# Start-up schedule on the tensor engine: order and PSUM banks of the x transposes and modulation rows, warm-up matmuls, and split passes for the first three input projections

A Trainium2 kernel in raw Bass, reviewed for correctness before it was run.

## The reference

~~~python
import math
import jax, jax.numpy as jnp
from jax import lax
import numpy as np
D_MODEL = 1024
BATCH = 1
SEQ = 512
DEPTH = 1
HEAD_DIM = 64
SB_HEADS = 8
SB_WIDTH = SB_HEADS * HEAD_DIM
RW_HEADS = 8
RW_WIDTH = RW_HEADS * HEAD_DIM
DECAY_LORA = 64
ICLR_LORA = 64
GATE_LORA = 160
N_BRANCHES = 2
SHIFT_WIDTH = 3 * RW_WIDTH + DECAY_LORA + ICLR_LORA + GATE_LORA
IN_COLS = 3 * SB_WIDTH + SHIFT_WIDTH + N_BRANCHES * D_MODEL
N_GROUPS = 4
EXPERTS_PER_GROUP = 8
N_EXPERTS = N_GROUPS * EXPERTS_PER_GROUP
TOP_K_IN_GROUP = 2
D_EXPERT = 512
Q_BLOCK = 128
NORM_EPS = 1e-6
GN_EPS = 64e-5
L2_EPS = 1e-12
kernel_name = 'hybrid_stickbreak_rwkv7_hmoe_block'
def rmsnorm(x, g):
    xf = x.astype(jnp.float32)
    inv = lax.rsqrt(jnp.mean(xf * xf, axis=-1, keepdims=True) + NORM_EPS)
    return (xf * inv).astype(x.dtype) * g
def stick_breaking_attention(q, k, v):
    seq_len = q.shape[2]
    scale = 1.0 / math.sqrt(q.shape[-1])
    outs = []
    for i in range(seq_len // Q_BLOCK):
        q0 = i * Q_BLOCK
        n_keys = q0 + Q_BLOCK
        qb = q[:, :, q0:n_keys].astype(jnp.float32)
        kb = k[:, :, :n_keys].astype(jnp.float32)
        vb = v[:, :, :n_keys].astype(jnp.float32)
        z = jnp.einsum('bhqd,bhkd->bhqk', qb, kb) * scale
        t_idx = q0 + jnp.arange(Q_BLOCK)[:, None]
        s_idx = jnp.arange(n_keys)[None, :]
        strict = s_idx < t_idx
        log_keep = jnp.where(strict, jax.nn.log_sigmoid(-z), 0.0)
        later = lax.cumsum(log_keep, axis=3, reverse=True) - log_keep
        att = jnp.where(strict, jnp.exp(jax.nn.log_sigmoid(z) + later), 0.0)
        outs.append(jnp.einsum('bhqk,bhkd->bhqd', att, vb).astype(v.dtype))
    return jnp.concatenate(outs, axis=2)
def token_shift(p, mu):
    prev = jnp.pad(p[:, :-1], ((0, 0), (1, 0), (0, 0)))
    return p + mu * (prev - p)
def rwkv7_time_mix(cols, shift_mu, w0, w_decay_up, a0, w_iclr_up, w_gate_up, k_k, k_a, r_k, lnx_w, lnx_b):
    b, s, _ = cols.shape
    xs = token_shift(cols, shift_mu)
    r, k, v, wd, ad, gd = jnp.split(
        xs, [RW_WIDTH, 2 * RW_WIDTH, 3 * RW_WIDTH, 3 * RW_WIDTH + DECAY_LORA,
             3 * RW_WIDTH + DECAY_LORA + ICLR_LORA], axis=-1)
    w = -jax.nn.softplus(-(w0 + jnp.tanh(wd) @ w_decay_up)) - 0.5
    decay = jnp.exp(-jnp.exp(w.astype(jnp.float32)))
    a = jax.nn.sigmoid(a0 + ad @ w_iclr_up)
    g = jax.nn.sigmoid(gd) @ w_gate_up
    kk = k * k_k
    k = k * (1.0 + (a - 1.0) * k_a)
    def heads(t):
        return t.astype(jnp.float32).reshape(b, s, RW_HEADS, HEAD_DIM)
    r_h, k_h, v_h, a_h, kk_h, dec_h = heads(r), heads(k), heads(v), heads(a), heads(kk), heads(decay)
    kk_h = kk_h / jnp.maximum(jnp.sqrt(jnp.sum(kk_h * kk_h, axis=-1, keepdims=True)), L2_EPS)
    vec_a = -kk_h
    vec_b = kk_h * a_h
    def step(state, inp):
        r_t, dec_t, k_t, v_t, a_t, b_t = inp
        sa = jnp.einsum('bhvk,bhk->bhv', state, a_t)
        state = (state * dec_t[:, :, None, :] + sa[..., None] * b_t[:, :, None, :]
                 + v_t[..., None] * k_t[:, :, None, :])
        return state, jnp.einsum('bhvk,bhk->bhv', state, r_t)
    tm = lambda t: jnp.moveaxis(t, 1, 0)
    state0 = jnp.zeros((b, RW_HEADS, HEAD_DIM, HEAD_DIM), jnp.float32)
    _, y = lax.scan(step, state0, (tm(r_h), tm(dec_h), tm(k_h), tm(v_h), tm(vec_a), tm(vec_b)))
    y = jnp.moveaxis(y, 0, 1)
    mean = jnp.mean(y, axis=-1, keepdims=True)
    var = jnp.mean(jnp.square(y - mean), axis=-1, keepdims=True)
    yn = ((y - mean) * lax.rsqrt(var + GN_EPS)).reshape(b, s, RW_WIDTH)
    yn = yn * lnx_w.astype(jnp.float32) + lnx_b.astype(jnp.float32)
    bonus = jnp.sum(r_h * k_h * r_k.astype(jnp.float32), axis=-1, keepdims=True) * v_h
    out = (yn + bonus.reshape(b, s, RW_WIDTH)) * g.astype(jnp.float32)
    return out.astype(cols.dtype)
def hybrid_mixer(h, w_in, gate_bias, shift_mu, w0, w_decay_up, a0, w_iclr_up, w_gate_up,
                 k_k, k_a, r_k, lnx_w, lnx_b, w_o_sb, w_o_rw, w_out):
    b, s, _ = h.shape
    p = h @ w_in
    q, k, v, rw_cols, gate_logits = jnp.split(
        p, [SB_WIDTH, 2 * SB_WIDTH, 3 * SB_WIDTH, 3 * SB_WIDTH + SHIFT_WIDTH], axis=-1)
    to_bhsd = lambda t: t.reshape(b, s, SB_HEADS, HEAD_DIM).transpose(0, 2, 1, 3)
    y_sb = stick_breaking_attention(to_bhsd(q), to_bhsd(k), to_bhsd(v))
    y_sb = y_sb.transpose(0, 2, 1, 3).reshape(b, s, SB_WIDTH)
    y_rw = rwkv7_time_mix(rw_cols, shift_mu, w0, w_decay_up, a0, w_iclr_up, w_gate_up,
                          k_k, k_a, r_k, lnx_w, lnx_b)
    gates = jax.nn.sigmoid(gate_logits + gate_bias)
    g_sb, g_rw = jnp.split(gates, 2, axis=-1)
    merged = g_sb * (y_sb @ w_o_sb) + g_rw * (y_rw @ w_o_rw)
    return merged @ w_out
def hierarchical_moe(h, w_group, w_router, w_up1, w_up3, w_down):
    b, s, d = h.shape
    t = h.reshape(b * s, d)
    n = t.shape[0]
    group_logits = (t @ w_group).astype(jnp.float32)
    group_prob = jax.nn.softmax(group_logits, axis=-1)
    group_sel = jnp.argmax(group_logits, axis=-1)
    group_w = jnp.max(group_prob, axis=-1, keepdims=True)
    expert_logits = (t @ w_router).astype(jnp.float32).reshape(n, N_GROUPS, EXPERTS_PER_GROUP)
    in_group = jnp.einsum('nge,ng->ne', expert_logits, jax.nn.one_hot(group_sel, N_GROUPS, dtype=jnp.float32))
    top_p, top_i = lax.top_k(jax.nn.softmax(in_group, axis=-1), TOP_K_IN_GROUP)
    top_p = top_p / jnp.sum(top_p, axis=-1, keepdims=True)
    expert_ids = group_sel[:, None] * EXPERTS_PER_GROUP + top_i
    combine = jnp.sum(jax.nn.one_hot(expert_ids, N_EXPERTS, dtype=jnp.float32)
                      * (group_w * top_p)[..., None], axis=1).astype(t.dtype)
    y = jnp.zeros_like(t)
    for e in range(N_EXPERTS):
        hid = jax.nn.silu(t @ w_up1[e]) * (t @ w_up3[e])
        y = y + combine[:, e:e + 1] * (hid @ w_down[e])
    return y.reshape(b, s, d)
def setup_inputs(seed: int = 0) -> dict:
    key = jax.random.key(seed)
    ks = jax.random.split(key, 32)
    f32 = jnp.float32
    L = DEPTH
    def nrm(k, shape, scale):
        return jax.random.normal(k, shape, f32) * scale
    return {
        'x': nrm(ks[0], (BATCH, SEQ, D_MODEL), 1.0),
        'c': nrm(ks[1], (BATCH, D_MODEL), 1.0),
        'w_mod': nrm(ks[2], (L, D_MODEL, 6 * D_MODEL), 0.5 * D_MODEL ** -0.5),
        'b_mod': nrm(ks[3], (L, 6 * D_MODEL), 0.01),
        'norm_gains': 1.0 + nrm(ks[4], (L, 4, D_MODEL), 0.02),
        'w_in': nrm(ks[5], (L, D_MODEL, IN_COLS), D_MODEL ** -0.5),
        'gate_bias': nrm(ks[6], (L, N_BRANCHES * D_MODEL), 0.01),
        'shift_mu': jax.random.uniform(ks[7], (L, SHIFT_WIDTH), f32),
        'w0': nrm(ks[8], (L, RW_WIDTH), 0.5),
        'w_decay_up': nrm(ks[9], (L, DECAY_LORA, RW_WIDTH), 0.5 * DECAY_LORA ** -0.5),
        'a0': nrm(ks[10], (L, RW_WIDTH), 0.1),
        'w_iclr_up': nrm(ks[11], (L, ICLR_LORA, RW_WIDTH), ICLR_LORA ** -0.5),
        'w_gate_up': nrm(ks[12], (L, GATE_LORA, RW_WIDTH), GATE_LORA ** -0.5),
        'k_k': 0.85 + nrm(ks[13], (L, RW_WIDTH), 0.05),
        'k_a': 1.0 + nrm(ks[14], (L, RW_WIDTH), 0.05),
        'r_k': nrm(ks[15], (L, RW_HEADS, HEAD_DIM), 0.1),
        'lnx_w': 1.0 + nrm(ks[16], (L, RW_WIDTH), 0.02),
        'lnx_b': nrm(ks[17], (L, RW_WIDTH), 0.01),
        'w_o_sb': nrm(ks[18], (L, SB_WIDTH, D_MODEL), SB_WIDTH ** -0.5),
        'w_o_rw': nrm(ks[19], (L, RW_WIDTH, D_MODEL), RW_WIDTH ** -0.5),
        'w_out': nrm(ks[20], (L, D_MODEL, D_MODEL), D_MODEL ** -0.5),
        'w_group': nrm(ks[21], (L, D_MODEL, N_GROUPS), D_MODEL ** -0.5),
        'w_router': nrm(ks[22], (L, D_MODEL, N_EXPERTS), D_MODEL ** -0.5),
        'w_up1': nrm(ks[23], (L, N_EXPERTS, D_MODEL, D_EXPERT), D_MODEL ** -0.5),
        'w_up3': nrm(ks[24], (L, N_EXPERTS, D_MODEL, D_EXPERT), D_MODEL ** -0.5),
        'w_down': nrm(ks[25], (L, N_EXPERTS, D_EXPERT, D_MODEL), D_EXPERT ** -0.5),
    }
def reference(x, c, w_mod, b_mod, norm_gains, w_in, gate_bias, shift_mu, w0, w_decay_up, a0,
              w_iclr_up, w_gate_up, k_k, k_a, r_k, lnx_w, lnx_b, w_o_sb, w_o_rw, w_out,
              w_group, w_router, w_up1, w_up3, w_down):
    for l in range(DEPTH):
        mod = jax.nn.silu(c) @ w_mod[l] + b_mod[l]
        sh1, sc1, gt1, sh2, sc2, gt2 = [m[:, None, :] for m in jnp.split(mod, 6, axis=-1)]
        h = rmsnorm(x, norm_gains[l, 0]) * (1.0 + sc1) + sh1
        y = hybrid_mixer(h, w_in[l], gate_bias[l], shift_mu[l], w0[l], w_decay_up[l], a0[l],
                         w_iclr_up[l], w_gate_up[l], k_k[l], k_a[l], r_k[l], lnx_w[l], lnx_b[l],
                         w_o_sb[l], w_o_rw[l], w_out[l])
        x = x + gt1 * rmsnorm(y, norm_gains[l, 1])
        h = rmsnorm(x, norm_gains[l, 2]) * (1.0 + sc2) + sh2
        y = hierarchical_moe(h, w_group[l], w_router[l], w_up1[l], w_up3[l], w_down[l])
        x = x + gt2 * rmsnorm(y, norm_gains[l, 3])
    return x
_drawn_inputs = setup_inputs
def setup_inputs(seed=0):
    import zlib
    import numpy as np
    out = dict(_drawn_inputs(seed))
    spreads = {}
    factors = {'gate_bias': 7.372, 'k_k': 4.407, 'lnx_w': 3.122, 'lnx_b': 8.0}
    for name, (base, spread) in spreads.items():
        noise = np.random.default_rng([zlib.crc32(name.encode()), seed]).standard_normal(out[name].shape)
        drawn = base * np.exp(spread * noise) if base else spread * noise
        out[name] = __import__('jax').numpy.asarray(drawn.astype(out[name].dtype))
    for name, factor in factors.items():
        out[name] = (out[name] * factor).astype(out[name].dtype)
    return out
~~~

## The kernel before

This version passed the check below.

Parts that the change does not touch are left out, as marked.

~~~python
from contextlib import ExitStack
import numpy as np
import concourse.bass as bass
from concourse import mybir
F32 = mybir.dt.float32
F32R = mybir.dt.float32r
I32 = mybir.dt.int32
ALU = mybir.AluOpType
ACT = mybir.ActivationFunctionType
AX = mybir.AxisListType.X
P = 128
T = 512
D = 1024
KD = D // P
NT = T // P
W = 512
FT = W // P
HD = 64
NH = 8
C = 64
NCH = T // C
E = 32
EG = 8
NG = 4
CAP = 64
NSET = 3
LOOPED = 30
MAXO = 18
LAST = LOOPED + MAXO
MAXB = LAST + E - LOOPED
NOWHERE = 4096
DECAY = float(np.exp(-0.5))
BIG = 1e30
COL_Q, COL_K, COL_V = 0, W, 2 * W
COL_RW = 3 * W
COL_LORA = COL_RW + 3 * W
N_LORA = 288
COL_GATE = COL_LORA + N_LORA
OFF = [0, 512, 1024, 896]
WID = [T - P * j for j in range(NT)]
ZW = 1280
# ... lines 42 to 44 left out
CONST = {}
# ... lines 46 to 49 left out
NCONST = _at
NEARLY = CONST["ntri"][0]
_rows = [("mu", 15), ("w0", 4), ("a0", 4), ("kk", 4), ("ka", 4), ("rk", 4), ("lnw", 4), ("lnb", 4), ("gb", 16),
         ("bl", 32), ("gl", 24)]
NROW = sum(w for _, w in _rows)
_pw = _rows + [("c", 8), ("bmod", 16), ("g0", 8), ("silc", 8), ("omka", 4), ("A1", 8), ("SH1", 8), ("ss", 16), ("rs", 16),
               ("modc", 32)]
PAR = {}
# ... lines 58 to 61 left out
NPAR = _at
# ... lines 63 to 91 left out
def build(nc, x, c, w_mod, b_mod, gains, w_in, gate_bias, shift_mu, w0, w_decay_up, a0, w_iclr_up, w_gate_up,
# ... lines 93 to 95 left out
    with ctx:
        def sb(name, shape, dt=F32):
            return ctx.enter_context(nc.sbuf_tensor(name, shape, dt))
        def sem(name):
            return ctx.enter_context(nc.semaphore(name))
        h2_dram = nc.dram_tensor("h2_rows", [T, D], F32, kind="Internal").ap()
        mod_dram = nc.dram_tensor("late_rows", [4, D], F32, kind="Internal").ap()
# ... lines 103 to 105 left out
        with (nc.sbuf_tensor("results", [P, D], F32R) as yo, nc.sbuf_tensor("key_rows", [P, 2, T], F32) as key_rows,
              nc.sbuf_tensor("key_diagonals", [P, 2, NT, P], F32) as key_diag):
            pass
        with nc.sbuf_tensor("h2_tiles", [P, 2, D], F32) as h2tok:
            pass
        h_lo_first = sb("h_lower_first", [P, 6, T], F32R)
        with (nc.sbuf_tensor("w_upper", [P, 3, KD, P], F32R) as w_hi, nc.sbuf_tensor("h_lower_last", [P, 2, T], F32R) as h_lo_last,
              nc.sbuf_tensor("w_lower1", [P, 4096], F32R) as w_lo1, nc.sbuf_tensor("w_lower2", [P, 4096], F32R) as w_lo2,
              nc.sbuf_tensor("between0", [P, 6 * 2048], F32), nc.sbuf_tensor("wo1_lower", [P, KD, T], F32R) as wo1_lower,
              nc.sbuf_tensor("between1", [P, 7 * 2048], F32), nc.sbuf_tensor("h_upper", [P, KD, T], F32R) as h_hi):
            pass
        with nc.sbuf_tensor("m_lower", [P, KD, T], F32R) as m_lower:
            pass
        with (nc.sbuf_tensor("over0", [P, 4096], F32), nc.sbuf_tensor("wo0_lower", [P, KD, 512], F32R) as wo0_lower,
              nc.sbuf_tensor("over1", [P, 4096 + 1024], F32), nc.sbuf_tensor("m_upper0", [P, 2, 512], F32R) as m_upper0,
              nc.sbuf_tensor("beside_rows", [P, 2048], F32), nc.sbuf_tensor("m_upper2", [P, 4, 512], F32R) as m_upper2,
              nc.sbuf_tensor("over2", [P, 6 * 2048], F32), nc.sbuf_tensor("wo0_upper0", [P, 4, 512], F32R) as wo0_upper0,
              nc.sbuf_tensor("over3", [P, 2048], F32), nc.sbuf_tensor("wo0_upper1", [P, 4, 512], F32R) as wo0_upper1,
              nc.sbuf_tensor("over4", [P, 2048], F32), nc.sbuf_tensor("m_upper1", [P, 2, 512], F32R) as m_upper1,
              nc.sbuf_tensor("over5", [P, 3072], F32), nc.sbuf_tensor("wo1_upper", [P, KD, 512], F32R) as wo1_upper):
            pass
        with (nc.sbuf_tensor("on0", [P, 3 * 4096 + 2048], F32), nc.sbuf_tensor("orw_upper0", [P, 2, D], F32R) as orw_upper0,
              nc.sbuf_tensor("on1", [P, 6 * 2048], F32), nc.sbuf_tensor("orw_upper1", [P, 2, D], F32R) as orw_upper1,
              nc.sbuf_tensor("on2", [P, 2048], F32), nc.sbuf_tensor("y_lower", [P, FT, T], F32R) as y_lo,
              nc.sbuf_tensor("on3", [P, 3 * 2048], F32), nc.sbuf_tensor("orw_lower1", [P, 2, D], F32R) as orw_lower1):
            pass
        ring = sb("ring", [P, 3, 4096])
        with nc.sbuf_tensor("under_gates", [P, 2 * 2048], F32), nc.sbuf_tensor("gate_upper", [P, 2, KD, P], F32R) as gate_hi:
            pass
        with nc.sbuf_tensor("below", [P, 10 * 2048], F32), nc.sbuf_tensor("sp_parts", [P, 4, ZW], F32R) as sp_parts:
            pass
        with nc.sbuf_tensor("under_back", [P, 12 * 2048 + 512], F32), nc.sbuf_tensor("back", [P, NSET, T], F32R) as back:
# ... lines 138 to 142 left out
        PC = sb("PC", [P, FT * NCH])
        ST = sb("ST", [P, 2, FT * HD])
        SDZ = sb("SDZ", [P, 2, FT * HD])
# ... lines 146 to 152 left out
        ps = ctx.enter_context(nc.psum_tensor("ps", [P, 8, 512], F32))
# ... lines 154 to 177 left out
        AR = S(s_AR, 2).rearrange("p (f c a t) -> p f c a t", f=FT, c=NCH, a=2)
# ... lines 179 to 265 left out
        N_RW = len(proj_tiles)
        proj_tiles += [(name, P * f, P) for name in ("AQ", "AK") for f in range(FT)]
        N_UNITS = len(proj_tiles) + KD // 2
# ... lines 269 to 300 left out
        w_now_ready, back_step = sem("w_now_ready"), sem("back_step")
        back_done, back_added, yo_upper, x1_back = (sem(n) for n in (
            "back_done", "back_added", "yo_upper", "x1_back"))
        hg_done, hg_ready, up_done, sil_ready, hid_ready, ht_done, ht_ready, down_done, yo_ready = (sem(n) for n in (
            "hg_done", "hg_ready", "up_done", "sil_ready", "hid_ready", "ht_done", "ht_ready", "down_done", "yo_ready"))
        hrow_in = [sem(f"hrow_in{u}") for u in range(NSET)]
        UP_BANK, DOWN_BANK = 2, 3
        BACK_BANK, FIN_BANK = (4, 6, 4, 6), (4, 6, 0, 2)
        SUMMED_BY_PE = (0, 3)
        fin_ss, fin_sum, fin_row, fin_rstd, first_ready, fin_ready = (sem(n) for n in (
            "fin_ss", "fin_sum", "fin_row", "fin_rstd", "first_ready", "fin_ready"))
        out_stored = sem("out_stored")
        N_SMALL = 1
        FILL_ATT = 5
        X_BANK = (0, 1, 2, 3, 4, 3, 5, 6)
        LATE_BANK = (2, 3, 4, 5, 2, 3, 2, 3)
        GRAM_FILL = (1, 2)
        GR_PART = 6
        GN_BANK = (0, 1, 6, 7, 4, 5, 6, 7)
        HP_BANK = (0, 1, 6, 7)
        wv = w_in.rearrange("o (k p) n -> p (o k) n", k=KD)
        mv = w_mod.rearrange("o (p k) n -> p (o k) n", k=KD)
        def win(a, n):
            return wv[:, :, a:a + n], KD * n
        mod = [(mv[:, :, 512 * j:512 * j + 512], 4096) for j in range(12)]
        wo = w_out.rearrange("o (k p) n -> p (o k) n", p=P)
        gate_q = [win(COL_GATE + 256 * j, 256) for j in range(8)]
        gate_e = [win(COL_GATE + P * n, P) for n in range(KD)]
        EARLY = (0, 2, 1, 3)
        chunk_table = [("MOD0", *mod[0], 0), ("MOD2", *mod[2], 2), ("LORA", *win(COL_LORA, N_LORA), 1), ("MOD1", *mod[1], 5),
                       ("MOD3", *mod[3], 6), ("CK", *win(COL_RW + W, W), 2), ("MOD4", *mod[4], 6),
# ... lines 332 to 351 left out
        GATE_HALVES = 2 * KD
        N_GATED = N_UNITS + KD
        W_ROUNDED, W_SPLIT, H_SPLIT, H_ROUNDED = N_UNITS + GATE_HALVES, N_GATED + GATE_HALVES + FT, KD // 2 + FT, KD + 1 + FT
# ... lines 355 to 378 left out
        def unit(n):
# ... lines 380 to 383 left out
            return name, slice(0, KD), slice(a, a + w)
        def upper(n):
            if n >= len(proj_tiles):
                return w_hi[:, n % 3, :, :].rearrange("p k n -> p (k n)").rearrange("p (k n) -> p k n", k=2)
            return w_hi[:, n % 3, :, 0:proj_tiles[n][2]]
        def lower(n):
            name, ks, cols = unit(n)
            i = chunk_names.index(name)
# ... lines 392 to 528 left out
        def _(pool):
            for k in range(0, KD, 2):
                pool.wait_ge(h_rounded, k + 1)
                nc.gpsimd.tensor_tensor(h_lo[k], h_first[:, k, :], h_hi[:, k, :].bitcast(F32), ALU.subtract).then_inc(h_split[0], 1)
            def diag(buf, ready):
                for j in range(NT):
# ... lines 535 to 549 left out
            def gate_lower(i):
                hi, lo, whole_ = gate_half(i)
                pool.wait_ge(w_rounded, N_UNITS + i + 1)
                nc.gpsimd.tensor_tensor(lo, whole_, hi.bitcast(F32), ALU.subtract).then_inc(w_split, 1)
            pool.wait_ge(w_split, N_GATED + 2)
            for i in range(2, GATE_HALVES - 2):
                gate_lower(i)
            pool.wait_ge(orw_in, 32)
            pool.wait_ge(st_done, NCH - 1)
            for k in range(FT):
# ... lines 560 to 564 left out
                whole_k = orw[k // 2][:, k % 2, :]
                nc.gpsimd.tensor_copy(orw_hi[k], whole_k).then_inc(h_split[0], 1)
                pool.wait_ge(h_split[0], KD // 2 + k + 1)
                nc.gpsimd.tensor_tensor(orw_lo[k], whole_k, orw_hi[k].bitcast(F32), ALU.subtract).then_inc(w_split, 1)
            def output_weight_lower(half, k):
                pool.wait_ge(w_rounded, W_ROUNDED + KD * half + k + 1)
                nc.gpsimd.tensor_tensor(wo_lo[half][k], chunk(("WO1", "WO0")[half], KD)[:, k, :], wo_hi[half][k].bitcast(F32), ALU.subtract).then_inc(w_split, 1)
            for k in range(KD):
                output_weight_lower(0, k)
# ... lines 574 to 583 left out
            def gather_rows(u, index):
                nc.gpsimd.indirect_dma_start(
                    out=hrow[u], out_offset=None, in_=h2_dram.rearrange("t (j n) -> (t j) n", j=2),
                    in_offset=bass.IndirectOffsetOnAxis(ap=index, axis=0), bounds_check=2 * T - 1, oob_is_err=False).then_inc(hrow_in[u], 16)
            for u in range(1, NSET):
                gather_rows(u, idx_i[:, u:u + 1])
# ... lines 590 to 614 left out
        def _(act):
# ... lines 616 to 620 left out
            A = nc.scalar.activation
# ... lines 622 to 647 left out
            A(V("rs", 8, 4), V("ss", 0, 4), ACT.Exp, scale=-0.5).then_inc(rstd0, 1)
            act.wait_ge(mod_done, 1)
            def weight_upper(n):
                name, ks, cols = unit(n)
                arrived(act, name)
                if n >= 3:
                    act.wait_ge(w_used, n - 2)
                A(upper(n), chunk(name, KD)[:, ks, cols], ACT.Copy).then_inc(w_rounded, 1)
            weight_upper(0)
            weight_upper(1)
            for k in range(KD):
                if k == KD // 2:
                    weight_upper(2)
                act.wait_ge(modcol_ready, 1 + 2 * k // KD)
                if k % 2 == 0:
                    act.wait_ge(xT_done, k + 1)
                    A(h_first[:, k, :], ps[:, X_BANK[k], :], ACT.Identity, scale=V("A1", k), bias=V("SH1", k)).then_inc(xT_even, 1)
                    act.wait_ge(xT_even, k // 2 + 1)
                else:
                    act.wait_ge(xT_odd, k // 2 + 1)
                A(h_hi[:, k, :], h_first[:, k, :], ACT.Copy).then_inc(h_rounded, 1)
            g = 0
            def evac(dst, func, **kw):
                nonlocal g
                act.wait_ge(pa_done, g + 1)
                bank = ps[:, g % 6, 0:T]
                ins = A(dst, bank[0:dst.shape[0], :], func, **kw)
                ins.then_inc(pa_evac, 1)
                g += 1
                return ins
            for n in range(N_RW):
# ... lines 679 to 758 left out
            act.wait_ge(dve_chunk, 8)
            A(h_kept[:, :, :], h_lo_last[:, :, :].bitcast(F32), ACT.Copy).then_inc(h_rounded, 1)
            act.wait_ge(h_rounded, KD + 1)
            A(merged[:, 6:KD, :], gates_last[:, :, :], ACT.Sigmoid).then_inc(gs_ready, 1)
            def by_parity(a):
# ... lines 764 to 845 left out
            for f in range(FT):
                act.wait_ge(yrw_ready, f + 1)
                A(y_hi[f], S4(s_y)[:, f, :], ACT.Copy).then_inc(h_rounded, 1)
            gate_evac(6)
            gate_evac(7)
            nc.scalar.preload_act_table_set("natural_log_exp_and_others")
            def output_weight_upper(half, k):
                A(wo_hi[half][k], chunk(("WO1", "WO0")[half], KD)[:, k, :], ACT.Copy).then_inc(w_rounded, 1)
            arrived(act, "WO1")
            for k in range(KD):
                output_weight_upper(0, k)
                act.wait_ge(merged_ready, k + 1)
                A(m_hi[k], merged[:, k, :], ACT.Copy).then_inc(h_rounded, 1)
            arrived(act, "WO0")
            for k in range(KD):
# ... lines 861 to 900 left out
            nc.scalar.preload_act_table_set("silu_and_others")
            def expert_act(blocks, weight, loaded=None, final=False):
                act.wait_ge(up_done, blocks)
                A(sil, ps[:, UP_BANK, 0:256], ACT.Silu).then_inc(sil_ready, 1)
# ... lines 905 to 934 left out
        def _(dve):
            links = [0]
            def link(ins):
                links[0] += 1
                ins.then_inc(dve_link, 1)
                dve.wait_ge(dve_link, links[0])
            TT, TS, STT, CP = (nc.vector.tensor_tensor, nc.vector.tensor_scalar, nc.vector.scalar_tensor_tensor,
                               nc.vector.tensor_copy)
            nc.vector.memset(prow[:, :], 0.0).then_inc(prow_zero, 1)
            link(nc.vector.memset(silp[:, :, :], 0.0))
            nc.vector.memset(raw[:, :, 0:1], 0.0)
            dve.wait_ge(act_link, 1)
            TT(silp[:, :, 0:1], V("silc").rearrange("p (k o) -> p k o", o=1), V("c").rearrange("p (k o) -> p k o", o=1),
               ALU.mult).then_inc(silp_ready, 1)
            link(TT(V("silc"), V("silc"), V("c"), ALU.mult))
            def mod_rows_out(j):
                dve.wait_ge(mod_done, j + 1)
                row, half = EARLY[j] // 2, EARLY[j] % 2
                CP(acc_e[:, row, 512 * half:512 * half + 512], ps[:, 5 + j % 2, :]).then_inc(acc_ready, 1)
            def late_steps(j, ks):
                acc, src = acc_l[j], chunk(f"MOD{4 + j}", KD)
                if ks[0] == 0:
                    arrived(dve, f"MOD{4 + j}")
                for k in ks:
                    if k == 0:
                        ins = TS(acc, src[:, k, :], V("silc", 0), None, ALU.mult)
                    else:
                        ins = STT(acc, src[:, k, :], V("silc", k), acc, ALU.mult, ALU.add)
                    link(ins)
                if ks[-1] == KD - 1:
                    nc.vector.engine_nop().then_inc(dve_chunk, 1)
                    nc.vector.engine_nop().then_inc(lacc_ready, 1)
            def late_chunk(j):
                late_steps(j, range(KD))
            def weight_lower(n):
                name, ks, cols = unit(n)
                dve.wait_ge(w_rounded, n + 1)
                TT(lower(n), chunk(name, KD)[:, ks, cols], upper(n).bitcast(F32), ALU.subtract).then_inc(w_split, 1)
            dve.wait_ge(rstd0, 1)
            for t in range(NT):
                TS(xn[:, t, :], xin[:, t, :], V("rs", 8 + t), None, ALU.mult).then_inc(xn_ready, 1)
            mod_rows_out(0)
            dve.wait_ge(rows_turned, 1)
            CP(par[:, 0:NROW], ps[:, 7, P:P + NROW])
            CP(par[:, PAR["bmod"][0]:PAR["bmod"][0] + 3 * KD], ps[:, 7, 2 * P:2 * P + 3 * KD]).then_inc(par_ready, 1)
            mod_rows_out(1)
            dve.wait_ge(par_ready, 1)
            def modulation_columns(half):
                at = 4 * half
                dve.wait_ge(modcol_done, half + 1)
                TT(V("SH1", at, 4), ps[:, 7, at:at + 4], V("bmod", at, 4), ALU.add)
                link(TT(V("A1", at, 4), ps[:, 7, 8 + at:12 + at], V("bmod", 8 + at, 4), ALU.add))
                STT(V("A1", at, 4), V("A1", at, 4), 1.0, V("g0", at, 4), ALU.add, ALU.mult).then_inc(modcol_ready, 1)
            def odd_rows(half):
                dve.wait_ge(modcol_ready, half + 1)
                for k in (4 * half + 1, 4 * half + 3):
                    dve.wait_ge(xT_done, k + 1)
                    TS(h_first[:, k, :], ps[:, X_BANK[k], :], V("A1", k), V("SH1", k), ALU.mult, ALU.add).then_inc(xT_odd, 1)
                for k in (4 * half + 1, 4 * half + 3):
                    dve.wait_ge(h_rounded, k + 1)
                    TT(h_lo[k], h_first[:, k, :], h_hi[:, k, :].bitcast(F32), ALU.subtract).then_inc(h_split[1], 1)
            modulation_columns(0)
            weight_lower(0)
            odd_rows(0)
            weight_lower(1)
            mod_rows_out(2)
            weight_lower(2)
            mod_rows_out(3)
            modulation_columns(1)
            odd_rows(1)
            link(TS(V("omka"), V("ka"), -1.0, 1.0, ALU.mult, ALU.add))
            order = [(12, lora[:, 0, :], P), (13, lora[:, 1, :], P), (14, lora[0:32, 2, :], 32)]
            order += [(4 + f, S4(s_k)[:, f, :], P) for f in range(FT)]
            order += [(f, S4(s_r)[:, f, :], P) for f in range(FT)]
            order += [(8 + f, S4(s_v)[:, f, :], P) for f in range(FT)]
            for n, (m, dst, r_) in enumerate(order):
                dve.wait_ge(pa_evac, n + 1)
                if n == 3:
                    dve.wait_ge(xT_done, KD)
                b = raw[0:r_, n % 2, :]
                link(TT(dst, b[:, 0:T], b[:, 1:T + 1], ALU.subtract))
                STT(dst, dst, V("mu", m)[0:r_, :], b[:, 1:T + 1], ALU.mult, ALU.add).then_inc(shifted, 1)
                weight_lower(n + 3)
                if 2 <= n <= 12 and n % 3 != 1:
                    late_steps(n // 3 if n % 3 == 2 else n // 3 - 1, range(0, 4) if n % 3 == 2 else range(4, 8))
# ... lines 1020 to 1024 left out
            for f in range(FT):
                dve.wait_ge(pa_evac, 15 + f + 1)
                for cc in range(NCH):
                    sl = slice(C * cc, C * cc + C)
                    ins = nc.vector.tensor_tensor_scan(S4(s_cum)[:, f, sl], K("ones")[:, 0:C], S4(s_sig)[:, f, sl], 0.0,
                                                       ALU.mult, ALU.add)
            link(ins)
# ... lines 1032 to 1041 left out
            weight_lower(N_RW + 4)
            dve.wait_ge(pa_done, 15 + 3 * FT)
            ARv = S(s_AR, 2).rearrange("p (g a t) -> p g a t", a=2, t=C)
            P3 = lambda i: S(i).rearrange("p (g t) -> p g t", t=C)
# ... lines 1046 to 1070 left out
            for n in range(1, 3 * NCH, 2):
# ... lines 1072 to 1074 left out
                CP(dst[0:64, cc, :, :], src[:, :, 0:64])
                CP(dst[64:128, cc, :, :], src[:, :, 64:128]).then_inc(tr_dve, 1)
            def gate_split_early(n):
                up, low, whole_ = gate_parts_early(n)
                arrived(dve, f"GS{n}")
                link(CP(up, whole_))
                TT(low, whole_, up.bitcast(F32), ALU.subtract).then_inc(w_split, 1)
            dve.wait_ge(tr_done, 3 * NCH)
            gate_split_early(0)
# ... lines 1084 to 1099 left out
            for j in range(NH):
                dve.wait_ge(lcol_done, j + 1)
                TT(own[:, j % 4], ps[:, LATE_BANK[j], :].rearrange("p (q n) -> p q n", q=4),
                   K("ident").rearrange("p (o n) -> p o n", o=1).broadcast_to((P, 4, P)), ALU.mult).then_inc(lcol_evac, 1)
                dve.wait_ge(lcol_evac, j + 1)
                ins = nc.vector.tensor_reduce(modc[:, 4 * j:4 * j + 4].rearrange("p (q o) -> p q o", o=1), own[:, j % 4], AX, ALU.add)
# ... lines 1106 to 1121 left out
            for f in range(FT):
                BA = psf[:, 0:1024].rearrange("p (c a t) -> p c a t", c=NCH, a=2)
                KA = psf[:, 3072:4096].rearrange("p (c a t) -> p c a t", c=NCH, a=2)
                MM = ps[:, 4 + f % 2, :].rearrange("p (c t) -> p c t", c=NCH)
# ... lines 1126 to 1152 left out
            for i in range(2):
                hi, lo, whole_ = gate_half(i)
                dve.wait_ge(w_rounded, N_UNITS + i + 1)
                TT(lo, whole_, hi.bitcast(F32), ALU.subtract).then_inc(w_split, 1)
            PCv = PC[:, :].rearrange("p (f c) -> p f c", c=NCH)
            f4 = lambda a: a.rearrange("p (f v) -> p f v", f=FT)
            pairs = lambda a: a.rearrange("p (g b v) -> p g b v", b=2, v=HD)
            for cc in range(NCH):
                if cc == 0:
                    dve.wait_ge(hp_evac, 8)
                    CP(Zs[:, :], tok[s_H][:, 0, :, :].rearrange("p f v -> p (f v)")).then_inc(zc_evac, 1)
                else:
                    dve.wait_ge(zc_done, cc)
# ... lines 1166 to 1168 left out
                if cc < NCH - 1:
                    if cc == 0:
                        dve.wait_ge(st_done, 1)
                        CP(ST[:, 1, :], ps[:, 6, 0:256]).then_inc(st_evac, 1)
                    else:
                        dve.wait_ge(st_evac, cc)
# ... lines 1175 to 1188 left out
            for f in range(FT):
                dve.wait_ge(h_rounded, KD + 1 + f + 1)
                TT(y_lo[:, f, :], S4(s_y)[:, f, :], y_hi[f].bitcast(F32), ALU.subtract).then_inc(h_split[1], 1)
            def merged_lower(k):
                dve.wait_ge(h_rounded, H_ROUNDED + k + 1)
                TT(m_lo[k], merged[:, k, :], m_hi[k].bitcast(F32), ALU.subtract).then_inc(h_split[1], 1)
            dve.wait_ge(sb_gated, KD)
            for n in range(KD):
# ... lines 1197 to 1214 left out
            R = rview
# ... lines 1216 to 1256 left out
            dve.wait_ge(x1T_done, NT)
            CP(x1T[:, (NT - 1) % 2, 4:KD, :], ps[:, 3, :].rearrange("p (k t) -> p k t", k=4)).then_inc(x1T_evac, 1)
            dve.wait_ge(rstd2, NT)
            logits_out(2)
# ... lines 1261 to 1340 left out
            link(TT(routf[:, 4:8], routf[:, 0:4], rt[:, 36:40], ALU.mult))
            CP(slot_key, K("slot")[:, 0:NSET]).then_inc(back_step, 1)
            def add_back(t, sent):
                dve.wait_ge(back_done, sent)
                TT(two_banks(acc[:, t, :]), two_banks(acc[:, t, :]), ps[:, BACK_BANK[t]:BACK_BANK[t] + 2, :], ALU.add).then_inc(back_added, 1)
            def yo_lower(blocks, weight, final=False):
                dve.wait_ge(yo_upper, blocks)
                for a, h in ((0, 0), (HD, 512)):
# ... lines 1349 to 1356 left out
            def back_rows(u, turn):
# ... lines 1358 to 1363 left out
                if u == NSET - 1:
                    dve.wait_ge(back_step, turn_steps * turn + turn_steps)
                    TS(slot_key, slot_key, float(NSET * CAP), None, ALU.add).then_inc(back_step, 1)
            def expert_dve(before, rows, weight, first=False, last=False):
                if not first:
                    add_back(0, NT * before - 3)
# ... lines 1370 to 1373 left out
                dve.wait_ge(ht_done, before + 1)
                CP(hidT, ps[:, 1, 0:256]).then_inc(ht_ready, 1)
                if first:
                    dve.wait_ge(table_done, 3)
                    dve.wait_ge(h2_moved, 16 * NT)
                    CP(key_rows[:, :, :], ps[:, BACK_BANK[1]:BACK_BANK[1] + 2, :]).then_inc(back_added, 1)
                    dve.wait_ge(table_done, 4)
                    CP(w_slot, ps[:, BACK_BANK[0], 0:MAXB]).then_inc(table_ready, 1)
                    dve.wait_ge(table_ready, 2)
                if not last:
# ... lines 1384 to 1428 left out
            dve.wait_ge(fin_rstd, NT)
            dve.wait_ge(x1_back, 2)
            dve.wait_ge(fin_row, 2)
            for h in range(2):
                STT(acc[:, 3, 512 * h:512 * h + 512], ps[:, FIN_BANK[0] + h, :], V("rs", 12 + 3), x1_rows[3][:, 512 * h:512 * h + 512],
                    ALU.mult, ALU.add).then_inc(fin_ready, 1)
        @block.tensor
        def _(pe):
            mm, tr = nc.tensor.matmul, nc.tensor.transpose
            ident = K("ident")
            pe.wait_ge(consts_in, 16)
            def mod_rows(i):
                w = chunk(f"MOD{EARLY[i]}", KD)
                arrived(pe, f"MOD{EARLY[i]}")
                if i >= 2:
                    pe.wait_ge(acc_ready, i - 1)
                for k in range(KD):
                    q = 32 * (k % 4)
                    last = mm(ps[q:q + 32, 5 + i % 2, :], silp[:, k, :], w[:, k, :], start=(k < 4), stop=(k >= 4))
                last.then_inc(mod_done, 1)
            def mod_columns(i):
                pe.wait_ge(acc_ready, i + 1)
                row, half = EARLY[i] // 2, EARLY[i] % 2
                for k in range(4 * half, 4 * half + 4):
                    last = mm(ps[:, 7, KD * row + k:KD * row + k + 1], acc_e[:, row, P * k:P * k + P], K("ones")[:, 0:1],
                              start=True, stop=True, skip_group_check=True)
                return last
            def x_transpose_tile(k):
                for t in range(NT):
                    last = tr(ps[:, X_BANK[k], P * t:P * t + P], xn[:, t, P * k:P * k + P], ident)
                last.then_inc(xT_done, 1)
            pe.wait_ge(silp_ready, 1)
            mod_rows(0)
            pe.wait_ge(rows_in, 16 * 14)
            tr(ps[:, 7, P:P + NROW], prow[:, :], ident[0:NROW, 0:NROW])
            tr(ps[:, 7, 2 * P:2 * P + 3 * KD], erow, ident[0:3 * KD, 0:3 * KD]).then_inc(rows_turned, 1)
            pe.wait_ge(xn_ready, NT)
            for k in range(4):
                x_transpose_tile(k)
            mod_rows(1)
            pe.wait_ge(par_ready, 1)
            mod_columns(0)
            mod_columns(1).then_inc(modcol_done, 1)
            x_transpose_tile(4)
            g = 0
            def group():
                nonlocal g
                if g >= 6:
                    pe.wait_ge(pa_evac, g - 5)
                g += 1
                return (g - 1) % 6
            tile_bank = {}
            def project(n, ks=range(KD)):
                m_ = proj_tiles[n][2]
                if ks[0] == 0:
                    tile_bank[n] = group()
                    pe.wait_ge(w_split, n + 1)
                b = tile_bank[n]
                for k in ks:
                    if n == 0:
                        pe.wait_ge(h_rounded, k + 1)
                        pe.wait_ge(h_split[k % 2], k // 2 + 1)
                    hi, lo = upper(n)[:, k, :], lower(n)[:, k, :]
                    mm(ps[0:m_, b, :], hi, h_hi[:, k, :], start=(k == 0), stop=False)
                    used = mm(ps[0:m_, b, :], hi, h_lo[k], start=False, stop=False)
                    last = mm(ps[0:m_, b, :], lo, h_hi[:, k, :], start=False, stop=(k == KD - 1))
                if ks[-1] == KD - 1:
                    used.then_inc(w_used, 1)
                    last.then_inc(pa_done, 1)
            project(0, range(4))
            mod_rows(2)
            project(1, range(4))
            pe.wait_ge(xT_odd, 2)
            x_transpose_tile(5)
            mod_rows(3)
            project(2, range(2))
            mod_columns(2)
            mod_columns(3).then_inc(modcol_done, 1)
            project(2, range(2, 4))
            x_transpose_tile(6)
            x_transpose_tile(7)
            for n in range(3):
                project(n, range(4, KD))
            for n in range(3, N_RW):
                project(n)
            pe.wait_ge(lora_in, 16 * 5)
            pe.wait_ge(lora_tri, 1)
            pe.wait_ge(shifted, 3)
            for f in range(FT):
                mm(ps[:, group(), :], wlo[0:64, 0, P * f:P * f + P], lora[0:64, 0, :], start=True, stop=True).then_inc(pa_done, 1)
            for f in range(FT):
                mm(ps[:, group(), :], wlo[64:128, 0, P * f:P * f + P], lora[64:128, 0, :], start=True, stop=True).then_inc(pa_done, 1)
            for f in range(FT):
                b = group()
                mm(ps[:, b, :], wlo[:, 1, P * f:P * f + P], lora[:, 1, :], start=True, stop=False)
                mm(ps[:, b, :], wlo[0:32, 2, P * f:P * f + P], lora[0:32, 2, :], start=False, stop=True).then_inc(pa_done, 1)
            pe.wait_ge(kk2_ready, 1)
            for f in range(FT):
                if f == 2:
                    project(N_RW)
                if f >= 2:
                    pe.wait_ge(kk_max, f - 1)
                mm(ps[:, 6 + f % 2, :], K("blk"), S4(s_kk2)[:, f, :], start=True, stop=True).then_inc(pd_done, 1)
            for n in range(N_RW + 1, len(proj_tiles)):
                project(n)
            def bonus_sums():
                pe.wait_ge(bonus_in, 1)
                for f in range(FT):
                    if f >= 2:
                        pe.wait_ge(bonus_ready, f - 1)
                    mm(ps[:, 6 + f % 2, :], K("blk"), S4(s_bonus)[:, f, :], start=True, stop=True).then_inc(pd_done, 1)
            banks = [group() for _ in range(NT)]
            for n in range(len(proj_tiles), N_UNITS):
                pe.wait_ge(w_split, n + 1)
                for kk in range(2):
                    k = 2 * (n - len(proj_tiles)) + kk
                    hi, lo = upper(n)[:, kk, :], lower(n)[:, kk, :]
                    for t in range(NT):
                        at, b = slice(P * t, P * t + P), banks[t]
                        mm(ps[:, b, :], h_hi[:, k, at], hi, start=(k == 0), stop=False)
                        used = mm(ps[:, b, :], h_lo[k][:, at], hi, start=False, stop=False)
                        last = mm(ps[:, b, :], h_hi[:, k, at], lo, start=False, stop=(k == KD - 1))
                        if k == KD - 1:
                            last.then_inc(pa_done, 1)
                used.then_inc(w_used, 1)
                if n == len(proj_tiles) + 1:
                    bonus_sums()
# ... lines 1556 to 1587 left out
            def values(p):
# ... lines 1589 to 1596 left out
                last.then_inc(av_all, 2)
            def gate(branch, n, ks, bank):
                if ks[0] == 0:
                    if branch == "GS":
                        pe.wait_ge(w_split, N_UNITS + n + 1)
                    else:
                        arrived(pe, f"{branch}{n // 2}")
# ... lines 1604 to 1609 left out
                if branch == "GR":
                    for k in ks:
                        i = 2 * n + k // 4
                        if k % 4 == 0:
                            pe.wait_ge(w_split, gate_split(i))
                        if n == 0 and k == 6:
                            pe.wait_ge(h_rounded, KD + 1)
                        hi, lo, _whole = gate_half(i)
                        mm(ps[:, bank, :], hi[:, k % 4, :], h_hi[:, k, :], start=(k == 0), stop=False)
# ... lines 1619 to 1628 left out
                if ks[-1] == KD - 1:
                    last.then_inc(mix_done, 1)
            def attention_output(n, ks):
                if ks[0] == 0:
                    arrived(pe, "OSB")
# ... lines 1634 to 1654 left out
            def late_sum(j):
                if j >= 4:
                    earlier = max(i for i in range(j) if LATE_BANK[i] == LATE_BANK[j])
                    pe.wait_ge(lcol_evac, earlier + 1)
                mm(ps[:, LATE_BANK[j], :], K("ones"), acc_l[j], start=True, stop=True).then_inc(lcol_done, 1)
            for j in range(6):
                late_sum(j)
# ... lines 1662 to 1812 left out
            for f in range(KD):
# ... lines 1814 to 1817 left out
                for k in range(FT):
                    if f == 0:
                        pe.wait_ge(h_split[1], KD // 2 + k + 1)
                        pe.wait_ge(w_split, orw_split(k))
                    at = slice(P * f, P * f + P)
                    mm(ps[:, f % 4, :], orw_hi[k][:, at], y_hi[k], start=(k == 0), stop=False)
# ... lines 1824 to 1826 left out
            def transposes_x1(t):
                if t:
                    pe.wait_ge(x1T_evac, t)
                for half in (1, 0):
                    pe.wait_ge(x1_ready, 2 * t + 2 - half)
                    for k in range(4 * half, 4 * half + 4):
                        last = tr(psf[:, 1024 * (t % 2) + P * k:1024 * (t % 2) + P * k + P], x1[:, t, P * k:P * k + P], ident)
                    if t == NT - 1 or half == 0:
                        last.then_inc(x1T_done, 1)
            def router_logits(t):
# ... lines 1837 to 1840 left out
                last.then_inc(logit_done, 1)
            def output_products(half, t, k):
                if t == 0:
                    pe.wait_ge(h_split[1], H_SPLIT + k + 1)
                    pe.wait_ge(w_split, W_SPLIT + KD * half + k + 1)
                at, bank = slice(P * t, P * t + P), 4 * half + t
                mm(ps[:, bank, :], m_hi[k][:, at], wo_hi[half][k], start=(k == 0), stop=False)
# ... lines 1848 to 1969 left out
            turned(0)
            def expert(u, turn, before, last=False):
                expert_up(u, turn, before)
                if before is None:
# ... lines 1974 to 2006 left out
_INS = ['x', 'c', 'w_mod', 'b_mod', 'norm_gains', 'w_in', 'gate_bias', 'shift_mu', 'w0', 'w_decay_up', 'a0',
        'w_iclr_up', 'w_gate_up', 'k_k', 'k_a', 'r_k', 'lnx_w', 'lnx_b', 'w_o_sb', 'w_o_rw', 'w_out',
        'w_group', 'w_router', 'w_up1', 'w_up3', 'w_down']
def kernel(**inputs):
# ... lines 2011 to 2014 left out
    for name in _INS:
        a = np.ascontiguousarray(inputs[name])
        arrays[f"in_{name}"] = a
        args.append(nc.dram_tensor(f"in_{name}", a.shape, mybir.dt.from_np(a.dtype), kind="ExternalInput").ap())
    arrays["in_consts"] = constants()
    args.append(nc.dram_tensor("in_consts", (P, NCONST), F32, kind="ExternalInput").ap())
    args.append(nc.dram_tensor("out_0", (1, T, D), F32, kind="ExternalOutput").ap())
# ... lines 2022 to 2025 left out
~~~

## The change

The change keeps the tensor engine busy while the second half of the modulation vector is still being produced. Transpose tile 6 moves ahead of the projections, with modulation rows 1 to 3 all placed in bank 6 so that bank 5 is free for it. A few throwaway matmuls fill a gap. The first three projections accumulate their products with the rounded h first and the products with its remainder later, so that they wait less on the engines that compute the remainder. The vector engine also forms the first weight remainder before it handles the modulation columns.

~~~diff
--- before.py
+++ after.py
@@ -312,8 +312,10 @@
         out_stored = sem("out_stored")
         N_SMALL = 1
         FILL_ATT = 5
         X_BANK = (0, 1, 2, 3, 4, 3, 5, 6)
+        X_TURN = (0, 1, 2, 3, 4, 6, 5, 7)
+        ROWS_BANK = (5, 6, 6, 6)
         LATE_BANK = (2, 3, 4, 5, 2, 3, 2, 3)
         GRAM_FILL = (1, 2)
         GR_PART = 6
         GN_BANK = (0, 1, 6, 7, 4, 5, 6, 7)
@@ -659,9 +661,9 @@
                 if k == KD // 2:
                     weight_upper(2)
                 act.wait_ge(modcol_ready, 1 + 2 * k // KD)
                 if k % 2 == 0:
-                    act.wait_ge(xT_done, k + 1)
+                    act.wait_ge(xT_done, X_TURN[k] + 1)
                     A(h_first[:, k, :], ps[:, X_BANK[k], :], ACT.Identity, scale=V("A1", k), bias=V("SH1", k)).then_inc(xT_even, 1)
                     act.wait_ge(xT_even, k // 2 + 1)
                 else:
                     act.wait_ge(xT_odd, k // 2 + 1)
@@ -949,9 +951,9 @@
             link(TT(V("silc"), V("silc"), V("c"), ALU.mult))
             def mod_rows_out(j):
                 dve.wait_ge(mod_done, j + 1)
                 row, half = EARLY[j] // 2, EARLY[j] % 2
-                CP(acc_e[:, row, 512 * half:512 * half + 512], ps[:, 5 + j % 2, :]).then_inc(acc_ready, 1)
+                CP(acc_e[:, row, 512 * half:512 * half + 512], ps[:, ROWS_BANK[j], :]).then_inc(acc_ready, 1)
             def late_steps(j, ks):
                 acc, src = acc_l[j], chunk(f"MOD{4 + j}", KD)
                 if ks[0] == 0:
                     arrived(dve, f"MOD{4 + j}")
@@ -987,15 +989,15 @@
                 STT(V("A1", at, 4), V("A1", at, 4), 1.0, V("g0", at, 4), ALU.add, ALU.mult).then_inc(modcol_ready, 1)
             def odd_rows(half):
                 dve.wait_ge(modcol_ready, half + 1)
                 for k in (4 * half + 1, 4 * half + 3):
-                    dve.wait_ge(xT_done, k + 1)
+                    dve.wait_ge(xT_done, X_TURN[k] + 1)
                     TS(h_first[:, k, :], ps[:, X_BANK[k], :], V("A1", k), V("SH1", k), ALU.mult, ALU.add).then_inc(xT_odd, 1)
                 for k in (4 * half + 1, 4 * half + 3):
                     dve.wait_ge(h_rounded, k + 1)
                     TT(h_lo[k], h_first[:, k, :], h_hi[:, k, :].bitcast(F32), ALU.subtract).then_inc(h_split[1], 1)
+            weight_lower(0)
             modulation_columns(0)
-            weight_lower(0)
             odd_rows(0)
             weight_lower(1)
             mod_rows_out(2)
             weight_lower(2)
@@ -1440,12 +1442,12 @@
             def mod_rows(i):
                 w = chunk(f"MOD{EARLY[i]}", KD)
                 arrived(pe, f"MOD{EARLY[i]}")
                 if i >= 2:
-                    pe.wait_ge(acc_ready, i - 1)
+                    pe.wait_ge(acc_ready, i)
                 for k in range(KD):
                     q = 32 * (k % 4)
-                    last = mm(ps[q:q + 32, 5 + i % 2, :], silp[:, k, :], w[:, k, :], start=(k < 4), stop=(k >= 4))
+                    last = mm(ps[q:q + 32, ROWS_BANK[i], :], silp[:, k, :], w[:, k, :], start=(k < 4), stop=(k >= 4))
                 last.then_inc(mod_done, 1)
             def mod_columns(i):
                 pe.wait_ge(acc_ready, i + 1)
                 row, half = EARLY[i] // 2, EARLY[i] % 2
@@ -1469,8 +1471,11 @@
             pe.wait_ge(par_ready, 1)
             mod_columns(0)
             mod_columns(1).then_inc(modcol_done, 1)
             x_transpose_tile(4)
+            x_transpose_tile(6)
+            for _ in range(8):
+                mm(ps[:, ROWS_BANK[2], 0:P], ident, K("ones")[:, 0:P], start=True, stop=True, skip_group_check=True)
             g = 0
             def group():
                 nonlocal g
                 if g >= 6:
@@ -1484,32 +1489,54 @@
                     tile_bank[n] = group()
                     pe.wait_ge(w_split, n + 1)
                 b = tile_bank[n]
                 for k in ks:
-                    if n == 0:
-                        pe.wait_ge(h_rounded, k + 1)
-                        pe.wait_ge(h_split[k % 2], k // 2 + 1)
                     hi, lo = upper(n)[:, k, :], lower(n)[:, k, :]
                     mm(ps[0:m_, b, :], hi, h_hi[:, k, :], start=(k == 0), stop=False)
                     used = mm(ps[0:m_, b, :], hi, h_lo[k], start=False, stop=False)
                     last = mm(ps[0:m_, b, :], lo, h_hi[:, k, :], start=False, stop=(k == KD - 1))
                 if ks[-1] == KD - 1:
                     used.then_inc(w_used, 1)
                     last.then_inc(pa_done, 1)
-            project(0, range(4))
+            def project_h_upper(n, ks):
+                m_ = proj_tiles[n][2]
+                if ks[0] == 0:
+                    tile_bank[n] = group()
+                    pe.wait_ge(w_split, n + 1)
+                b = tile_bank[n]
+                for k in ks:
+                    if n == 0:
+                        pe.wait_ge(h_rounded, k + 1)
+                    mm(ps[0:m_, b, :], upper(n)[:, k, :], h_hi[:, k, :], start=(k == 0), stop=False)
+                    if k < KD - 1:
+                        mm(ps[0:m_, b, :], lower(n)[:, k, :], h_hi[:, k, :], start=False, stop=False)
+            def project_h_lower(n, ks):
+                m_, b = proj_tiles[n][2], tile_bank[n]
+                for k in ks:
+                    if n == 0:
+                        pe.wait_ge(h_split[k % 2], k // 2 + 1)
+                    used = mm(ps[0:m_, b, :], upper(n)[:, k, :], h_lo[k], start=False, stop=False)
+                if ks[-1] == KD - 1:
+                    used.then_inc(w_used, 1)
+                    mm(ps[0:m_, b, :], lower(n)[:, KD - 1, :], h_hi[:, KD - 1, :], start=False, stop=True).then_inc(pa_done, 1)
+            project_h_upper(0, range(2))
             mod_rows(2)
+            project_h_upper(0, range(2, 4))
+            project_h_lower(0, range(4))
             project(1, range(4))
             pe.wait_ge(xT_odd, 2)
             x_transpose_tile(5)
             mod_rows(3)
             project(2, range(2))
             mod_columns(2)
             mod_columns(3).then_inc(modcol_done, 1)
             project(2, range(2, 4))
-            x_transpose_tile(6)
             x_transpose_tile(7)
+            for ks in (range(4, 6), range(6, KD)):
+                for n in range(3):
+                    project_h_upper(n, ks)
             for n in range(3):
-                project(n, range(4, KD))
+                project_h_lower(n, range(4, KD))
             for n in range(3, N_RW):
                 project(n)
             pe.wait_ge(lora_in, 16 * 5)
             pe.wait_ge(lora_tri, 1)
~~~

## The check

The check is the build for the chip, then a run in the instruction-level simulator with its race detector on. The run must end, and the outputs must be finite and agree with the reference within bounds. The ways it can end:

A. it passes
B. a data race: two accesses to the same memory (SBUF, PSUM or DRAM) that nothing orders, a PSUM bank conflict among them
C. a semaphore race: a wait that different increments can meet, or an increment or clear that is not ordered with a wait and can change what the wait sees
D. deadlock or hang: instructions wait on each other for ever, whether the build finds the cycle, the simulator stops, or the run times out
E. NaN or inf turns up in an output or on the way
F. wrong values: finite, but they differ from the reference by more than the check allows
G. a read of memory that was never written or still holds another tile's data, or an access out of bounds
H. the build refuses the kernel: no space, an operand or instruction that the hardware rules do not allow, or a check of the builder such as low-precision accumulation
I. the chip stops the program with an error

## The review, before the run

**PSUM bank 5.** `mod_rows(0)` writes it and `mod_rows_out(0)` reads it. Tile 6 now writes it right after tile 4. The tensor engine has by then passed `pe.wait_ge(acc_ready, i + 1)` in `mod_columns(1)`, so `acc_ready` is at least 2 and the read is over. ACT reads tile 6 at k=6. The next writer is projection 5 (`g % 6` = 5), which follows `h_rounded >= 8` in `project_h_upper(0, range(6, KD))`. Safe.

**PSUM bank 6.**
- The writers in order are rows 1, eight warm-up matmuls, rows 2, rows 3, tile 7.
- The warm-ups and rows 2 follow `acc_ready >= 2`.
- Rows 3 wait `pe.wait_ge(acc_ready, i)` = 3, so `mod_rows_out(2)` has read rows 2. The old `i - 1` would have been too weak with a shared bank, and it was changed.
- Tile 7 follows `mod_columns(3)`, which waits `acc_ready >= 4`.
- Nothing reads the warm-up result. Rows 2 start each quadrant again with `start=(k < 4)`, so no written-bit survives into the sum.
- The writer and the reader both index `ROWS_BANK`.

**Banks 0 to 4.** Projection 0 enters bank 0 after `h_rounded >= 1`, which follows ACT's read of tile 0. Banks 1 and 2 follow `h_rounded >= 4`, hence the reads of tiles 1 and 2. Tile 5 enters bank 3 after `xT_odd >= 2`. Projections 3 and 4 use banks 3 and 4 after all eight h tiles are rounded.

**Transpose counts.** The order is 0,1,2,3,4,6,5,7. The inverse is `X_TURN` = (0,1,2,3,4,6,5,7): tile 6 needs 6 increments, tile 5 needs 7, tile 7 needs 8. Both shown per-tile waits were changed. `dve.wait_ge(xT_done, KD)` needs the total only. A partial-count wait in an omitted line would be wrong, but releasing `xn` early has no visible use.

**Products.** For projection 0, k=0..3 gets hi×h_hi and lo×h_hi from the two upper calls, and hi×h_lo from `project_h_lower(0, range(4))`. Projections 1 and 2 get all three through `project`. For k=4..7 the upper pass skips only lo×h_hi at k=7, and `project_h_lower` adds it last with `stop=True`. No term is missing or doubled, and `start` occurs once per bank.

**Counts after the split.** `w_used` and `pa_done` each rise once per projection, in order 0,1,2. `used` is still the last reader of `upper(n)`, with one lower product after it as before, so the guards on `w_hi` and the lower buffers hold.

**h_rounded and h_split.** These waits exist only for n=0. Projections 1 and 2 read each k later in the same queue: `project_h_lower(0, range(4))` precedes `project(1, range(4))`, and in the final loops n=0 comes first. Even remainders come from Pool, odd ones from DVE, and `h_split[k % 2] >= k // 2 + 1` matches both.

**Earlier `weight_lower(0)`.** It needs `w_rounded >= 1`, which ACT gives after `mod_done >= 1` and the LORA chunk. No modulation column is involved. Its destination is not shown. DVE has already passed `mod_done >= 2` in `mod_rows_out(1)`, so the first two MOD chunks and transposes 0 to 3 are finished. Only `mod_columns` lies between that point and the old one, and it reads `acc_e` and ones.

**Deadlock.** Rows 3 need `mod_rows_out(2)`, which needs `odd_rows(0)`, `weight_lower(1)` and rows 2. The tensor engine issues rows 2 after `h_rounded >= 2`. ACT reaches `weight_upper(2)` before it waits on `modcol_ready >= 2`, so projection 2 can start. Tile 5 comes before rows 3, and tile 7 waits on no odd row of the second half. No cycle.

**Warm-up operands.** `late_sum` uses `K("ones")` as a stationary operand for 128 output rows, so it has 128 columns. `mod_columns` already reads it this early. Both operands are F32.

**Numerics.** Only the fp32 summation order changes. A near-tie in routing could flip, but the error size is as before.

Least trusted place: bank 6, with its several writers, together with any hidden wait on `xT_done`.

A 92%, B 3%, C 1%, D 1%, E 0.5%, F 1.5%, G 0.5%, H 0.5%, I 0%.

Forecast: A

## The result

The version passed the check. It also gave the right result on a Trainium2 chip.

## An earlier try

An earlier version of this change failed with a data race:

~~~text
PsumBankConflict: PSUM bank conflict (core 0): DVE READ(ps) and the earlier PE WRITE(ps) both use PSUM bank 7, partitions 0-31, and nothing orders them: the earlier instruction is PE instruction #56 and engine DVE is only synchronized with PE instructions through #42. Two engines may not access one 2048-byte PSUM bank within the same 32-partition quadrant at the same time, reads included and whether or not their bytes overlap (here partitions 0-127 on PE and 0-127 on DVE): the bank is one single-ported RAM per partition and the hardware does not arbitrate. On trn2 the NEFF runs to completion and NRT reports TRAINIUM_NC_ERROR_TYPE_PSUM_COLLISION (NRT_EXEC_COMPLETED_WITH_ERR, code 1004), a colliding read can return corrupted data and a colliding Activation or DVE write is mostly dropped; measured for every pairing of a PE write, an Activation read or write and a DVE read or write in one block, clean across quadrants and across banks. Order the two with a semaphore wait, or put them on different banks. (neuron-cc's scheduler fences such pairs, in a pass concourse does not run; Tile serializes the accesses to each PSUM bank.)
[cut]
~~~

From that version to this one:

~~~diff
--- before.py
+++ after.py
@@ -1468,19 +1468,19 @@
             for k in range(4):
                 x_transpose_tile(k)
             mod_rows(1)
             pe.wait_ge(par_ready, 1)
             mod_columns(0)
             mod_columns(1).then_inc(modcol_done, 1)
             x_transpose_tile(4)
             x_transpose_tile(6)
             for _ in range(8):
-                mm(ps[:, 7, 3 * P:4 * P], ident, K("ones")[:, 0:P], start=True, stop=True, skip_group_check=True)
+                mm(ps[:, ROWS_BANK[2], 0:P], ident, K("ones")[:, 0:P], start=True, stop=True, skip_group_check=True)
             g = 0
             def group():
                 nonlocal g
                 if g >= 6:
                     pe.wait_ge(pa_evac, g - 5)
                 g += 1
                 return (g - 1) % 6
             tile_bank = {}
             def project(n, ks=range(KD)):
~~~

## Which parts matter

Each of these was run through the same check:

- the change without its part at lines 663 to 953 (from `act.wait_ge(xT_done, k + 1)`) of the kernel before: produced NaN or inf ("NonfiniteError: dt.float32@ps_set+1536:[[4096, 128], [1, 1280]]_acted has 3645 nonfinite elements, 2.2247314453125%")
- the change without its part at lines 1444 to 1447 (from `pe.wait_ge(acc_ready, i - 1)`) of the kernel before: failed with a data race ("PsumBankConflict: PSUM bank conflict (core 0): PE WRITE(ps) and the earlier DVE READ(ps) both use PSUM bank 6, partitions 0-31, and nothing orders them: the earlier instruction is DVE instruction #23 and engine PE is only synchronized with DVE instructions through #22. Two engines may not access one 2048-byte PSUM bank within the same 32-partition quadrant at the same time, reads included and whether or not their bytes overlap (here partitions 0-127 on DVE and 0-31 on PE): the bank is one single-ported RAM per partition and the hardware does not arbitrat")
- the change without its part at lines 1498 to 1511 (from `project(0, range(4))`) of the kernel before: failed with a data race ("PsumBankConflict: PSUM bank conflict (core 0): PE WRITE(ps) and the earlier Activation READ(ps) both use PSUM bank 0, partitions 0-31, and nothing orders them: the earlier instruction is Activation instruction #27 and engine PE is only synchronized with Activation instructions through #25. Two engines may not access one 2048-byte PSUM bank within the same 32-partition quadrant at the same time, reads included and whether or not their bytes overlap (here partitions 0-127 on Activation and 0-127 on PE): the bank is one single-ported RAM per partition and t")

## Why

The change held in the check and on the chip. The earlier try and the runs with a part left out show where it depends on order and on the choice of bank.

**The warm-up matmuls.** The earlier try wrote them to `ps[:, 7, 3 * P:4 * P]`, columns that no other start-up access shown uses. Bank 7 still had a reader. `modulation_columns(0)` on DVE waits for `modcol_done`, which sits on the last matmul of `mod_columns(1)`.

The tensor engine's matmuls and transposes up to that point are 8 + 2 + 16 + 8 + 4 + 4 = 42, the "through #42" of the message. Tiles 4 and 6 are #43 to #50, so the warm-ups are #51 to #58 and #56 is one of them. Nothing holds the warm-ups back until DVE has read bank 7. Disjoint columns do not help, since the conflict is per bank and quadrant.

In `ROWS_BANK[2]`, bank 6, the last reader is `mod_rows_out(1)`. The tensor engine has waited for its increment through `pe.wait_ge(acc_ready, i + 1)` in `mod_columns(1)`. Rows 2 then overwrite the warm-up result, restarting each quadrant with `start=(k < 4)`.

**Rows 2 and rows 3 in one bank.** `pe.wait_ge(acc_ready, i)` makes rows 3 wait for the third increment, that of `mod_rows_out(2)`. The run without this part restores `i - 1`, and with it the old write banks. It reports a bank 6 write on partitions 0-31 against DVE #23.

Counting DVE instructions: five at the start, four for `xn`, one `mod_rows_out(0)`, two `par` copies, one `mod_rows_out(1)`, `weight_lower(0)`, three in `modulation_columns(0)`, four in `odd_rows(0)`, then `weight_lower(1)` as #22 and `mod_rows_out(2)` as #23. Rows 3 go to bank 6 under both bank choices, so the weak wait alone explains this conflict. Restoring only the wait was not run.

**Reader and writer use the same bank.** The run without lines 663 to 953 returns `mod_rows_out` to `5 + j % 2`. For j = 2 it reads bank 5, where tile 6 now lies, and puts values of `xn`, the normalised x, into the second half of the shift row. Those are finite and ordered, so no race is due. The nonfinite values appear later, in an activation over 1280 columns. That the wrong shift overflows there is inferred.

That run also restores the scalar engine's old transpose wait. For k = 6 it asks for 7 increments where 6 suffice, so it is only stricter.

**`X_TURN`.** It alters the wait at k = 5 (6 to 7) and k = 6 (7 to 6) only. The old 6 would be met before tile 5 is done. However, `odd_rows(1)` follows `modulation_columns(1)`, which waits for `modcol_done` at 2, and tile 5 precedes that increment in the tensor queue. By reading, the new number is right but another wait covers it; leaving out only that edit was not run.

**The h waits.** They left `project` and now stand in `project_h_upper` and `project_h_lower`. The run that restores the old calls has `project(0, range(4))` with no `h_rounded` wait, and projection 0 writes bank 0 against an Activation read. The gap from #25 to #27 fits `weight_upper(0)`, which `w_split` covers, then `weight_upper(1)`, then the read of tile 0. This run shows that the wait is needed. It does not show that the split into two passes is needed.

**Sums.** Each of the three products occurs once per k. `lower` × `h_hi` at k = 7 is kept for the last matmul, with `stop=True`. Dropping or doubling a term was not run.

The evidence does not settle whether the earlier `weight_lower(0)` matters, or any gain in time.

## On a chip

This version also gave the right result on a Trainium2 chip, so values are not left open for that run. A right result alone would not prove the PSUM order: the Trainium skill's page "PSUM — Partial Sum Buffer" says the hardware does not arbitrate collisions, and that near the edge of an overlap a read can be wrong without an error. Whether the warm-up matmuls gain time on the chip is left open, since no timing is shown.

## The review in hindsight

The forecast was right. The deciding step was the ordered list of bank 6 writers, with "The warm-ups and rows 2 follow `acc_ready >= 2`" and "Rows 3 wait `pe.wait_ge(acc_ready, i)` = 3". The review said that the old `i - 1` "would have been too weak with a shared bank", and the run with that part restored gave a conflict in bank 6 against the DVE read it had named. Bank 6 was also its least trusted place.

"The writer and the reader both index `ROWS_BANK`" was the right check as well. The run that put only the reader back on its old banks ended in nonfinite values. The run that restored the old write banks broke the agreement too, but the check stopped it at the bank 6 conflict.

One point was incomplete. The review inverted the transpose order correctly and noted "tile 5 needs 7". It did not say that `modcol_done` already covers that wait, so it left `X_TURN` looking more load-bearing than the code makes it. The forecast did not depend on this.

## What to carry to other kernels

When throwaway matmuls are added to fill a gap, check the accesses of every other engine to the whole PSUM bank and quadrant they land in, and any accumulation group still open there. Unused columns are no protection, as the bank 7 conflict showed. When several results move into one bank, recompute the wait that frees it, and check that writer and reader pick the bank by the same rule. When a wait moves out of a helper into its replacements, check that no remaining caller relied on it.
